# A change to a kernel

A Trainium2 kernel in raw Bass for eight cores. Each change is traced through the code before it is run; then its result is given, and at the end why.

## The inputs

From the reference program:

~~~python
D_MODEL = 1024
BATCH = 8
SEQ = 4096
DEPTH = 1
MLSTM_HEADS = 4
MLSTM_DIM = D_MODEL
MLSTM_HEAD_DIM = MLSTM_DIM // MLSTM_HEADS
MLSTM_CHUNK = 64
CONV_WIDTH = 3
SGU_DIM = D_MODEL
SGU_GROUPS = 8
SGU_GROUP_DIM = SGU_DIM // SGU_GROUPS
SGU_CHUNK = 128
FF_DIM = 4 * D_MODEL
N_BRANCH = 2
N_GATE_ROWS = 4
F_BIAS_LO = 3.0
F_BIAS_HI = 6.0
EPS = 1e-6
IN_SIZES = (2 * MLSTM_DIM, MLSTM_DIM, MLSTM_DIM, SGU_DIM, SGU_DIM, N_BRANCH * D_MODEL, N_GATE_ROWS * MLSTM_HEADS)
D_IN = 2 * MLSTM_DIM + MLSTM_DIM + MLSTM_DIM + SGU_DIM + SGU_DIM + N_BRANCH * D_MODEL + N_GATE_ROWS * MLSTM_HEADS
kernel_name = 'hybrid_mlstm_sgu_block'
def setup_inputs(seed: int = 0) -> dict:
    key = jax.random.key(seed)
    ks = jax.random.split(key, 20)
    D = D_MODEL
    H = MLSTM_HEADS
    nrm = jax.random.normal
    f32 = jnp.float32
    x = nrm(ks[0], (BATCH, SEQ, D), f32)
    c = nrm(ks[1], (BATCH, D), f32)
    w_ada = nrm(ks[2], (DEPTH, D, 6 * D), f32) * (0.5 * D ** -0.5)
    b_ada = 0.01 * nrm(ks[3], (DEPTH, 6 * D), f32)
    norm1_g = 1.0 + 0.01 * nrm(ks[4], (DEPTH, D), f32)
    norm2_g = 1.0 + 0.01 * nrm(ks[5], (DEPTH, D), f32)
    w_in = nrm(ks[6], (DEPTH, D, D_IN), f32) * D ** -0.5
    f_lin = jnp.linspace(F_BIAS_LO, F_BIAS_HI, H, dtype=f32)
    zeros_h = jnp.zeros((H,), f32)
    b_if = jnp.stack([zeros_h, f_lin, zeros_h, f_lin])[None] + 0.1 * nrm(ks[7], (DEPTH, N_GATE_ROWS, H), f32)
    conv_w = nrm(ks[8], (DEPTH, CONV_WIDTH, 2 * MLSTM_DIM), f32) * CONV_WIDTH ** -0.5
    conv_b = 0.01 * nrm(ks[9], (DEPTH, 2 * MLSTM_DIM), f32)
    mh_g = 1.0 + 0.01 * nrm(ks[10], (DEPTH, MLSTM_DIM), f32)
    ln_v_g = 1.0 + 0.01 * nrm(ks[11], (DEPTH, SGU_DIM), f32)
    ln_v_b = 0.01 * nrm(ks[12], (DEPTH, SGU_DIM), f32)
    w_s = nrm(ks[13], (DEPTH, SGU_GROUPS, SGU_CHUNK, SGU_CHUNK), f32) * SGU_CHUNK ** -0.5
    b_s = 1.0 + 0.1 * nrm(ks[14], (DEPTH, SGU_GROUPS, SGU_CHUNK), f32)
    w_out = nrm(ks[15], (DEPTH, D, D), f32) * D ** -0.5
    w1 = nrm(ks[16], (DEPTH, D, FF_DIM), f32) * D ** -0.5
    w2 = nrm(ks[17], (DEPTH, FF_DIM, D), f32) * FF_DIM ** -0.5
    normf_g = 1.0 + 0.01 * nrm(ks[18], (D,), f32)
    return {'x': x, 'c': c, 'w_ada': w_ada, 'b_ada': b_ada, 'norm1_g': norm1_g, 'norm2_g': norm2_g,
            'w_in': w_in, 'b_if': b_if, 'conv_w': conv_w, 'conv_b': conv_b, 'mh_g': mh_g,
            'ln_v_g': ln_v_g, 'ln_v_b': ln_v_b, 'w_s': w_s, 'b_s': b_s, 'w_out': w_out,
            'w1': w1, 'w2': w2, 'normf_g': normf_g}
~~~

## The kernel

This version passes the check below. Parts that the changes do not touch are left out, as marked.

~~~python
import numpy as np
import ml_dtypes
from contextlib import ExitStack
import concourse.bass as bass
import concourse.mybir as mybir
from concourse.bass_utils import run_bass_kernel_spmd
F32 = mybir.dt.float32
BF16 = mybir.dt.bfloat16
ALU = mybir.AluOpType
AF = mybir.ActivationFunctionType
D = 1024
S = 4096
NT = 32
DIN = 8208
EPS = 1e-6
ARENA_WORDS = 52992
ENGS = ["pe", "act", "dve", "pool", "sp"]
class Res:
    __slots__ = ("name", "lw", "rd")
    def __init__(self, name):
        self.name = name
        self.lw = None
        self.rd = []
class DSem:
    __slots__ = ("handle", "n", "last")
    def __init__(self, handle):
        self.handle = handle
        self.n = 0
        self.last = None
class Op:
    __slots__ = ("eng", "fn", "deps", "gid", "seg", "signal", "dsem", "dval", "count", "occ", "lat",
                 "pos", "fin", "nrem", "succ", "rdy", "waits", "is_bar", "line", "soft", "_excl", "rank")
SYNC_LAT = 0.35
class Sched:
    def __init__(self):
        self.all = []
        self.res = {}
        self.seg = 0
        self.by_rank = set()
        self.lead = 0
    def R(self, *key):
        r = self.res.get(key)
        if r is None:
            r = Res(key)
            self.res[key] = r
        return r
    def op(self, eng, fn, reads=(), writes=(), dsem=None, occ=0.3, lat=None):
        o = Op()
        o.eng = eng
        o.fn = fn
        o.gid = len(self.all)
        o.rank = o.gid - self.lead
        o.seg = self.seg
        o.signal = False
        o.dsem = dsem
        o.dval = 0
        o.count = 0
        o.occ = occ
        o.lat = occ if lat is None else lat
        o.is_bar = False
        import sys as _sys
        f_ = _sys._getframe(1)
        while f_.f_code.co_name != "build_program" and f_.f_back is not None and f_.f_code.co_name not in ("chunk_pair", "prep_part", "p2_proj", "ffn1"):
            f_ = f_.f_back
        o.line = f_.f_lineno
        deps = {}
        soft = set()
        hard = set()
        def add(d, is_soft=False):
            if d is not None and d.seg == o.seg:
                deps[d.gid] = d
                (soft if is_soft else hard).add(d.gid)
        excl = [r for r in reads if r.name[0] == "bank" and r not in writes]
        if excl:
            reads = [r for r in reads if r.name[0] != "bank"]
        for r in reads:
            add(r.lw)
        for w in writes:
            add(w.lw)
            for rr in w.rd:
                add(rr)
        for w in excl:
            lw = w.lw
            if lw is not None:
                add(lw, is_soft=(lw.eng == eng and w in getattr(lw, "_excl", ())))
            for rr in w.rd:
                add(rr)
        o._excl = excl
        writes = list(writes) + excl
        if dsem is not None:
            add(dsem.last, is_soft=True)
            dsem.n += 1
            o.dval = 16 * dsem.n
            dsem.last = o
        o.soft = soft - hard
        o.deps = list(deps.values())
        for r in reads:
            if r.rd and r.rd[-1].seg != o.seg:
                r.rd = []
            r.rd.append(o)
        for w in writes:
            w.lw = o
            w.rd = []
        self.all.append(o)
        return o
    def barrier(self):
        self.seg += 1
    def schedule(self):
        import heapq
        nseg = self.seg + 1
        segs = [[] for _ in range(nseg)]
        for o in self.all:
            segs[o.seg].append(o)
        order = {e: [] for e in ENGS}
        for si, ops in enumerate(segs):
            for o in ops:
                o.succ = []
                o.nrem = len(o.deps)
                o.rdy = 0.0
            for o in ops:
                for d in o.deps:
                    d.succ.append(o)
            urgent = si in self.by_rank
            ready = {e: [] for e in ENGS}
# ... lines 125 to 179 left out
        for e in ENGS:
            seen = {}
            for o in order[e]:
# ... lines 183 to 197 left out
                for key, (val, d) in need.items():
                    seen[key] = val
                    if d.dsem is None:
                        d.signal = True
                    o.waits.append(d)
        for e in ENGS:
            c = 0
# ... lines 205 to 209 left out
def build_program(debug=False, stop_after=99):
    nc = bass.Bass("TRN2", target_bir_lowering=False)
    SCH = Sched()
    R = SCH.R
    def din(name, shape, dt=F32):
        return nc.dram_tensor(name, list(shape), dt, kind="ExternalInput").ap()
    x = din("x", [S, D])
    c_b = din("c_b", [128, 8])
    w_ada = din("w_ada", [D, 6 * D])
    b_ada = din("b_ada", [1, 6 * D])
    n1gb = din("n1gb", [128, D])
    n2gp = din("n2gp", [128, 8])
    w_in = din("w_in", [D, DIN])
    bifb = din("bifb", [128, 512])
    cwp = din("cwp", [128, 48])
    cbp = din("cbp", [128, 16])
    mhgb = din("mhgb", [128, D])
    lngb = din("lngb", [128, D])
    lnbb = din("lnbb", [128, D])
    wsT = din("wsT", [128, 1024])
    bsp = din("bsp", [128, 8])
# ... lines 231 to 234 left out
    cmask = din("cmask", [128, 640])
    identb = din("identb", [128, 128], BF16)
    out = nc.dram_tensor("out", [S, D], F32, kind="ExternalOutput").ap()
    sk = "ExternalOutput" if debug else "Internal"
    mod_d = nc.dram_tensor("mod_d", [6 * D], F32, kind=sk).ap()
    mix_d = nc.dram_tensor("mix_d", [S, D], BF16, kind=sk).ap()
    hf_d = [nc.dram_tensor(f"hf{j}_d", [S, 256], F32, kind=sk).ap() for j in range(2)]
    wq_d = [nc.dram_tensor(f"wq{j}_d", [128, 8, 768], BF16, kind=sk).ap() for j in range(4)]
    wg_d = [nc.dram_tensor(f"wg{j}_d", [128, 8, 512], BF16, kind=sk).ap() for j in range(4)]
    mixa_d = nc.dram_tensor("mixa_d", [S, D], BF16, kind=sk).ap()
    x1_d = nc.dram_tensor("x1_d", [S, D], F32, kind=sk).ap()
    es = ExitStack()
    with es:
        arena = es.enter_context(nc.sbuf_tensor("arena", [128, ARENA_WORDS], F32))
        ps_all = es.enter_context(nc.psum_tensor("ps", [128, 4096], F32))[:, :]
        banks = [ps_all[:, i * 512:(i + 1) * 512] for i in range(8)]
        esem = {e: es.enter_context(nc.semaphore(f"sem_{e}")) for e in ENGS}
        nsem = [0]
        def new_dsem():
            nsem[0] += 1
            return DSem(es.enter_context(nc.semaphore(f"dsem{nsem[0]}")))
        ptr = [0]
        def alloc(shape, dt=F32):
            n = 1
            for s_ in shape[1:]:
                n *= s_
            nb = n * (4 if dt == F32 else 2)
            nb = (nb + 31) // 32 * 32
            off = ptr[0]
            ptr[0] += nb
            assert (ptr[0] <= top[0] or off >= top[0]) and ptr[0] <= ARENA_WORDS * 4, ("arena overflow", ptr[0], top[0])
            ap = arena[:, off // 4:(off + nb) // 4]
            if dt != F32:
                ap = ap.bitcast(dt)
            ap = ap[:, 0:n]
            if len(shape) == 3:
                ap = ap.rearrange("p (a b) -> p a b", a=shape[1], b=shape[2])
            return ap
        top = [ARENA_WORDS * 4]
        def alloc_top(shape, dt=F32):
            n = 1
            for s_ in shape[1:]:
                n *= s_
            nb = (n * (4 if dt == F32 else 2) + 31) // 32 * 32
            top[0] -= nb
            save = ptr[0]
            ptr[0] = top[0]
            ap = alloc(shape, dt)
            ptr[0] = save
            return ap
        def bank_bf(i):
            return banks[i][:, :].bitcast(BF16)
        def PB(i):
            return R("bank", i)
        def nfree(ap):
            n = 1
            for s_ in ap.shape[1:]:
                n *= s_
            return n
        def E(eng, fn, reads=(), writes=(), occ=0.3):
            return SCH.op(eng, fn, reads, writes, occ=occ)
        def DMA(q, o_ap, i_ap, reads, writes, sem, **kw):
            if q == "pool":
                sem = new_dsem()
            nbytes = nfree(o_ap) * o_ap.shape[0] * (4 if o_ap.dtype == F32 else 2)
            return SCH.op(q, lambda e, o_ap=o_ap, i_ap=i_ap, kw=kw: e.dma_start(out=o_ap, in_=i_ap, **kw),
                          reads, writes, dsem=sem, occ=0.4 if q == "sp" else 1.5, lat=3.0 + nbytes / (200e3 if q == 'sp' else 120e3))
        def MMG(items, reads, writes):
            def fn(e, items=items):
                ins = None
                for (o_, l_, r_, st, sp) in items:
                    ins = e.matmul(o_, l_, r_, start=st, stop=sp)
                return ins
            t = 0.0
            for (o_, l_, r_, st, sp) in items:
                t += max(64, nfree(r_)) * 0.000417 * (4 if l_.dtype == F32 else 1) + 0.0025
            return SCH.op("pe", fn, reads, writes, occ=t, lat=t + 0.15)
        def TRG(items, reads, writes):
            def fn(e, items=items):
                ins = None
                for (o_, i_) in items:
                    ins = e.transpose(o_, i_, ident)
                return ins
            t = 0.065 * len(items)
            return SCH.op("pe", fn, reads, writes, occ=t, lat=t + 0.15)
        def ACTF(o_, i_, func, reads, writes, eng="act", **kw):
            t = 0.17 + nfree(o_) * 0.000833 + (0.19 if "accum_out" in kw else 0.0)
            t += 0.093 * sum(not isinstance(kw.get(n_, 1.0), float) for n_ in ("scale", "bias"))
            return SCH.op("act", lambda e, o_=o_, i_=i_, func=func, kw=kw: e.activation(o_, i_, func, **kw),
                          reads, writes, occ=t)
        def vcost(eng, o_):
            if eng == "dve":
                return 0.16 if nfree(o_) < 16 else 0.18 + nfree(o_) * 0.00104
            return 0.15 + nfree(o_) * 0.0022
        def TS(eng, o_, i_, s1, s2, op0, op1, reads, writes):
            t = vcost(eng, o_) if eng == "dve" else 0.2 + nfree(o_) * 0.0012
            if op1 is None:
                return E(eng, lambda e, o_=o_, i_=i_: e.tensor_scalar(o_, i_, s1, None, op0), reads, writes, t)
            return E(eng, lambda e, o_=o_, i_=i_: e.tensor_scalar(o_, i_, s1, s2, op0, op1), reads, writes, t)
        def TT(eng, o_, a_, b_, op, reads, writes):
            return E(eng, lambda e, o_=o_, a_=a_, b_=b_, op=op: e.tensor_tensor(o_, a_, b_, op), reads, writes,
                     0.6 if op == ALU.pow else vcost(eng, o_))
        def STT(o_, a_, sc, b_, op0, op1, reads, writes):
            return E("dve", lambda e, o_=o_, a_=a_, sc=sc, b_=b_, op0=op0, op1=op1:
                     e.scalar_tensor_tensor(o_, a_, sc, b_, op0, op1), reads, writes, vcost("dve", o_))
        def RSTD(ve_ap, out_ap, r_in, r_out):
            return TT("pool", out_ap, ve_ap, neghalf[:, 0:1], ALU.pow, [r_in, RC], [r_out])
        csem = new_dsem()
        RC = R("consts")
        ident = alloc([128, 128], BF16)
        cm = alloc([128, 640])
        maskF = cm[:, 0:128]
        maskB = cm[:, 128:256]
        ones = cm[:, 256:384]
        maskFq = cm[:, 384:512]
        maskBq = cm[:, 512:640]
        neghalf = alloc([128, 8])
        cB = alloc([128, 8])
        bifs = alloc([128, 512])
        cws = alloc([128, 48])
        cbs = alloc([128, 16])
        bss = alloc([128, 8])
        n2gs = alloc([128, 8])
        for (dst, src) in [(ident, identb), (cm, cmask), (cB, c_b), (bifs, bifb), (cws, cwp), (cbs, cbp),
                           (bss, bsp), (n2gs, n2gp)]:
            DMA("sp", dst, src, [], [RC], csem)
        E("pool", lambda e: e.memset(neghalf, -0.5), [], [RC])
        hT = alloc([128, 8, S], BF16)
        base_persist = ptr[0]
        def RH(i):
            return R("hT", i)
        cact = alloc([128, 8])
        csig = alloc([128, 8])
        bada_s = alloc([1, 6 * D])
        NW0 = 4
        rowb = [alloc([1, 512]) for _ in range(NW0)]
        wst = [alloc([128, 8, 512]) for _ in range(NW0)]
        wst_sem = [new_dsem() for _ in range(NW0)]
        row_sem = [new_dsem() for _ in range(NW0)]
        DMA("sp", bada_s[0:1, :], b_ada[0:1, :], [], [RC], csem)
        ACTF(cact, cB, AF.Silu, [RC], [R("cact")])
        RMOD = R("mod_d")
        for nb in range(12):
            b = nb % NW0
            DMA("sp", wst[b], w_ada[:, nb * 512:(nb + 1) * 512].rearrange("(kc p) n -> p kc n", p=128),
                [], [R("wst", b)], wst_sem[b])
            MMG([(banks[b][0:1, 0:512], cact[:, kc:kc + 1], wst[b][:, kc, :], kc == 0, kc == 7) for kc in range(8)],
                [R("cact"), R("wst", b)], [PB(b)])
            TT("dve", rowb[b][0:1, :], banks[b][0:1, 0:512], bada_s[0:1, nb * 512:(nb + 1) * 512], ALU.add,
               [PB(b), RC], [R("rowb", b)])
            DMA("sp", mod_d[nb * 512:(nb + 1) * 512].rearrange("(o n) -> o n", o=1), rowb[b][0:1, :],
                [R("rowb", b)], [RMOD], row_sem[b])
        SCH.barrier()
        ptr[0] = base_persist
        wsgu = alloc([128, 8, 3072], BF16)
        wsgu_sem = new_dsem()
        RW = R("lnc")
        RWs = [R("wsgu", 0), R("wsgu", 1)]
        wss = alloc([128, 8, 128], BF16)
        def p2_weight_loads(after):
            DMA("pool", wsgu[:, :, 0:2048], w_in[:, 4096:6144].rearrange("(kc p) n -> p kc n", p=128), after, [RWs[0]], None)
            DMA("pool", wsgu[:, :, 2048:3072], w_in[:, 7168:8192].rearrange("(kc p) n -> p kc n", p=128), after, [RWs[1]], None)
            DMA("pool", wss, wsT.rearrange("p (g q) -> p g q", g=8), after, [R("wss")], None)
        lgs = alloc([128, D])
        lbs = alloc([128, D])
        DMA("sp", lgs, lngb, [], [RW], wsgu_sem)
        DMA("sp", lbs, lnbb, [], [RW], wsgu_sem)
        base_p2w = ptr[0]
        A1b = alloc([128, D])
        B1b = alloc([128, D])
        tln = alloc([128, D])
        n1s = tln
        p1sem = new_dsem()
        DMA("sp", n1s, n1gb, [], [R("p1c")], p1sem)
        DMA("sp", A1b, mod_d[1024:2048].partition_broadcast(128), [RMOD], [R("p1c")], p1sem)
        DMA("sp", B1b, mod_d[0:1024].partition_broadcast(128), [RMOD], [R("p1c")], p1sem)
        STT(A1b, A1b, 1.0, n1s, ALU.add, ALU.mult, [R("p1c")], [R("A1b")])
        NXB = 2
        xb = [alloc([128, D]) for _ in range(NXB)]
        xsem = [new_dsem() for _ in range(NXB)]
        junk = alloc([128, D], BF16)
        ss = alloc([128, 64])
        t1 = [alloc([128, D])]
        xh = [alloc([128, D], BF16)] * 2
        def phase1_tile(i):
            k3, k2 = i % NXB, i % 2
            DMA("sp", xb[k3], x[i * 128:(i + 1) * 128, :], [], [R("xb", k3)], xsem[k3])
            ACTF(junk, xb[k3], AF.Square, [R("xb", k3)], [R("junk"), R("ss", i)], accum_out=ss[:, i:i + 1])
            TS("dve", ss[:, 32 + i:33 + i], ss[:, i:i + 1], 1.0 / D, EPS, ALU.mult, ALU.add, [R("ss", i)], [R("ve", i)])
            RSTD(ss[:, 32 + i:33 + i], ss[:, i:i + 1], R("ve", i), R("rs", i))
            STT(t1[0], xb[k3], ss[:, i:i + 1], A1b, ALU.mult, ALU.mult, [R("xb", k3), R("rs", i), R("A1b")], [R("t1", 0)])
            TT("dve", xh[k2], t1[0], B1b, ALU.add, [R("t1", 0), R("p1c")], [R("xh", 0)])
            TRG([(bank_bf(7)[:, kc * 128:(kc + 1) * 128], xh[k2][:, kc * 128:(kc + 1) * 128]) for kc in range(8)],
                [R("xh", 0), RC], [PB(7)])
            ACTF(hT[:, :, i * 128:(i + 1) * 128], bank_bf(7).rearrange("p (a b) -> p a b", a=8, b=128), AF.Copy,
                 [PB(7)], [RH(i)])
        wg = alloc_top([128, 8, 16], BF16)
        DMA("pool", wg, w_in[:, 8192:8208].rearrange("(kc p) n -> p kc n", p=128), [], [R("wg")], None)
        precast = []
        for h in range(4):
            for j, c0 in enumerate((0, 1024, 2048)):
                precast.append((wq_d[h][:, :, j * 256:(j + 1) * 256], c0 + h * 256, R("wq_d", h, j)))
        for h in range(4):
            for j, c0 in enumerate((3072, 6144)):
                precast.append((wg_d[h][:, :, j * 256:(j + 1) * 256], c0 + h * 256, R("wg_d", h, j)))
        def cast_weights(i):
            if 8 <= i < 8 + len(precast):
                dst, c0, rr = precast[i - 8]
                DMA("pool", dst, w_in[:, c0:c0 + 256].rearrange("(kc p) n -> p kc n", p=128), [R("ss", i)], [rr], None)
        sg = [alloc([128, D])]
        gu = [alloc([128, D]) for _ in range(2)]
        gv = [alloc([128, D]) for _ in range(2)]
        vn = [alloc([128, D], BF16)] * 2
        yb = alloc([128, D])
        mxb = [alloc([128, D], BF16)] * 2
        mxb_sem = [new_dsem()] * 2
        st2 = alloc([128, 32 * 16])
        def RM(i):
            return R("mix_d", i)
        def p2_proj(i):
            for g in range(6):
                MMG([(banks[g][:, 0:512], hT[:, kc, i * 128:(i + 1) * 128], wsgu[:, kc, g * 512:(g + 1) * 512],
                      kc == 0, kc == 7) for kc in range(8)], [RH(i)] + RWs, [PB(g)])
        phase1_tile(0)
        phase1_tile(1)
        p2_weight_loads([R("ss", 1)])
        p2_proj(0)
        for i in range(NT):
            k = i % 2
            sb = i * 16
            if i + 2 < NT:
                phase1_tile(i + 2)
                cast_weights(i + 2)
            def act_u():
                for hh in range(2):
                    cs = slice(hh * 512, (hh + 1) * 512)
                    ACTF(gu[k][:, cs], banks[hh][:, :], AF.Gelu, [PB(hh)], [R("gu", k, hh)])
            def act_v():
                for hh in range(2):
                    cs = slice(hh * 512, (hh + 1) * 512)
                    ACTF(gv[k][:, cs], banks[2 + hh][:, :], AF.Gelu, [PB(2 + hh)], [R("gv", k, hh)])
                    E("dve", lambda e, o_=st2[:, sb + hh * 6:sb + hh * 6 + 6], i_=gv[k][:, cs]: e.bn_stats(o_, i_),
                      [R("gv", k, hh)], [R("st2", i, hh)])
            def act_m():
                for hh in range(2):
                    cs = slice(hh * 512, (hh + 1) * 512)
                    ACTF(sg[0][:, cs], banks[4 + hh][:, :], AF.Sigmoid, [PB(4 + hh)], [R("sg", 0, hh)])
            if i % 2 == 0:
                act_u(); act_v(); act_m()
            else:
                act_m(); act_v(); act_u()
            if i + 1 < NT:
                p2_proj(i + 1)
            E("dve", lambda e, o_=st2[:, sb + 12:sb + 14], i_=st2[:, sb:sb + 12]: e.bn_aggr(o_, i_),
              [R("st2", i, 0), R("st2", i, 1)], [R("mv", i)])
            TS("dve", st2[:, sb + 14:sb + 15], st2[:, sb + 13:sb + 14], EPS, None, ALU.add, None,
               [R("mv", i)], [R("ve2", i)])
            RSTD(st2[:, sb + 14:sb + 15], st2[:, sb + 15:sb + 16], R("ve2", i), R("rs2", i))
            STT(tln, gv[k], st2[:, sb + 12:sb + 13], lgs, ALU.subtract, ALU.mult,
                [R("gv", k, 0), R("gv", k, 1), R("mv", i), RW], [R("tln")])
            STT(vn[k], tln, st2[:, sb + 15:sb + 16], lbs, ALU.mult, ALU.add, [R("tln"), R("rs2", i), RW], [R("vn", 0)])
            for rnd in range(2):
                bk = 6
                MMG([(banks[bk][:, (g8 % 4) * 128:(g8 % 4 + 1) * 128], wss[:, g8, :], vn[k][:, g8 * 128:(g8 + 1) * 128],
                      True, True) for g8 in range(4 * rnd, 4 * rnd + 4)], [R("vn", 0), R("wss")], [PB(bk)])
                for g8 in range(4 * rnd, 4 * rnd + 4):
                    gs = slice(g8 * 128, (g8 + 1) * 128)
                    STT(yb[:, gs], banks[bk][:, (g8 % 4) * 128:(g8 % 4 + 1) * 128], bss[:, g8:g8 + 1], gu[k][:, gs],
                        ALU.add, ALU.mult, [PB(bk), RC, R("gu", k, g8 // 4)], [R("yb", g8)])
            TT("pool", mxb[k], yb, sg[0], ALU.mult,
               [R("yb", g8) for g8 in range(8)] + [R("sg", 0, 0), R("sg", 0, 1)], [R("mxb", 0)])
            DMA("sp", mix_d[i * 128:(i + 1) * 128, :], mxb[k], [R("mxb", 0)], [RM(i)], mxb_sem[k])
        SCH.barrier()
        ptr[0] = base_persist
        if stop_after <= 2:
            return finish(nc, SCH, esem, None)
        gsc = {nm: alloc([128, 128]) for nm in ["uF", "sF", "uB", "sB"]}
        wvi = alloc([128, 256])
        base_heads = ptr[0]
        G = alloc([128, 32, 16])
        SPf = alloc([128, 128])
        SPb = alloc([128, 128])
        tmpe = alloc([128, 128])
        RG = R("gates")
        for i in range(NT):
            MMG([(banks[0][:, i * 16:(i + 1) * 16], hT[:, kc, i * 128:(i + 1) * 128], wg[:, kc, :], kc == 0, kc == 7)
                 for kc in range(8)], [RH(i), R("wg")], [PB(0)])
        TT("dve", G.rearrange("p a b -> p (a b)"), banks[0][:, :], bifs, ALU.add, [PB(0), RC], [RG])
        for (SPx, c0, key) in [(SPf, 4, "SPf"), (SPb, 12, "SPb")]:
            ACTF(tmpe.rearrange("p (a b) -> p a b", a=32, b=4), G[:, :, c0:c0 + 4], AF.Exp, [RG], [R("tmpe")], scale=-1.0)
            ACTF(SPx, tmpe, AF.Ln, [R("tmpe")], [R(key)], bias=1.0)
        MMG([(banks[1][:, 0:128], maskF, SPf, True, True)], [R("SPf"), RC], [PB(1)])
        MMG([(banks[1][:, 128:256], maskB, SPb, True, True)], [R("SPb"), RC], [PB(1)])
        MMG([(banks[1][:, 256:384], ones, SPf, True, True)], [R("SPf"), RC], [PB(1)])
        MMG([(banks[1][:, 384:512], ones, SPb, True, True)], [R("SPb"), RC], [PB(1)])
        RGS = R("gsc")
        ACTF(gsc["sF"], banks[1][:, 256:384], AF.Exp, [PB(1)], [RGS], scale=-1.0)
        ACTF(gsc["sB"], banks[1][:, 384:512], AF.Exp, [PB(1)], [RGS], scale=-1.0)
        TT("dve", tmpe.rearrange("p (a b) -> p a b", a=32, b=4), banks[1][:, 0:128].rearrange("p (a b) -> p a b", a=32, b=4),
           G[:, :, 0:4], ALU.add, [PB(1), RG, R("SPf"), R("SPb")], [R("tmpe")])
        ACTF(gsc["uF"], tmpe, AF.Exp, [R("tmpe")], [RGS])
        TT("dve", tmpe.rearrange("p (a b) -> p a b", a=32, b=4), banks[1][:, 128:256].rearrange("p (a b) -> p a b", a=32, b=4),
           G[:, :, 8:12], ALU.add, [PB(1), RG, RGS], [R("tmpe")])
        ACTF(gsc["uB"], tmpe, AF.Exp, [R("tmpe")], [RGS])
        for ci, nm in enumerate(["F", "B"]):
# ... lines 540 to 546 left out
        ptr[0] = base_heads
        NS = 10
# ... lines 549 to 573 left out
        NSM = 8
        sml = alloc([128, NSM * 8])
        E("pool", lambda e: e.memset(halo, 0.0), [], [R("halo", c_) for c_ in range(4)])
        def RHF(hh_, i):
            return R("hf_d", hh_ % 2, i)
        def load_qkv(h):
            DMA("sp", wqkv, wq_d[h], [R("wq_d", h, j) for j in range(3)], [R("wqkv")], wqkv_sem)
        def load_og(h):
            DMA("sp", wog, wg_d[h], [R("wg_d", h, j) for j in range(2)], [R("wog")], wog_sem)
            DMA("sp", mhs[h % 2], mhgb[:, h * 256:(h + 1) * 256], [], [R("mhs", h % 2)], mhs_sem[h % 2])
        free_slots = list(range(NS))
        slot_of = {}
        BQ = [0, 1]
        BV, BOG, BN, BD = 2, 3, {"F": 4, "B": 5}, 6
        qctr = [0]
        def conv_w(h, ct):
            return (0 if ct < 2 else 8) + h * 2 + (ct % 2)
# ... lines 591 to 602 left out
        def prep_qk(h, b, ct):
# ... lines 604 to 609 left out
            RA = R("acc", a)
# ... lines 611 to 619 left out
            else:
                ACTF(kTb[b % 2][:, ct - 2, :], ac, AF.Silu, [RA, RC], [R("kT", b % 2, ct - 2)], bias=cbs[:, cti:cti + 1])
        def prep_v(h, b, pr):
            sl = slot_of[(h, b)]
            for j in range(2):
# ... lines 625 to 636 left out
        def prep_s(h, b):
# ... lines 638 to 652 left out
            ACTF(ktS[sl].rearrange("p a b -> p (a b)"), bank_bf(BV), AF.Copy, [PB(BV)], [R("kt", sl)])
        def prep_part(h, b, m):
            if m == 0:
                if b == 0:
# ... lines 657 to 708 left out
        def chunk_pair(hF, iF, hB, iB):
# ... lines 710 to 713 left out
            RSM = R("sml", t % NSM)
            if hF is not None:
                recur("F", hF, iF)
            if hB is not None:
                bsl = slice(iB * 128, (iB + 1) * 128)
                k3 = t % 3
                DMA("sp", hfi[k3], hf_d[hB % 2][bsl, :], [RHF(hB, iB)], [R("hfi", k3)], hfi_sem[k3])
# ... lines 721 to 723 left out
                RT = R("tg", k2)
# ... lines 725 to 749 left out
                DMA("sp", hf_d[hF % 2][fsl, :], hfo[k2], [R("hfo", k2)], [RHF(hF, iF)], hfo_sem[k2])
# ... lines 751 to 759 left out
                DMA("sp", mixa_d[bsl, hB * 256:(hB + 1) * 256], mxo[k2], [R("mxo", k2)], [R("mixa_d", iB, hB)], mxo_sem[k2])
# ... lines 761 to 777 left out
        ptr[0] = 0
        if stop_after <= 3:
            return finish(nc, SCH, esem, None)
        ptr[0] = base_persist - 8 * S * 2
        top[0] = ARENA_WORDS * 4
# ... lines 783 to 787 left out
        RWO = R("wo")
        RWF = R("wf")
# ... lines 790 to 803 left out
        DMA("sp", g1s, mod_d[2048:3072].partition_broadcast(128), [RMOD], [RWO], wosem)
        DMA("sp", g2s, mod_d[5120:6144].partition_broadcast(128), [RMOD], [RWF], wfsem)
        DMA("sp", nfs, nfgb, [], [RWF], wfsem)
        DMA("sp", A2p, mod_d[4096:5120].rearrange("(c p) -> p c", p=128), [RMOD], [RWF], wfsem,
            allow_slow_non_contiguous=True)
        DMA("sp", B2p, mod_d[3072:4096].rearrange("(c p) -> p c", p=128), [RMOD], [RWF], wfsem,
            allow_slow_non_contiguous=True)
# ... lines 811 to 822 left out
        def RX1(i):
            return R("x1_d", i)
# ... lines 825 to 828 left out
            DMA("sp", mxi[k3], mix_d[ts_, :], [RM(i)], [R("mxi", k3)], mxi_sem[k3])
            DMA("sp", xi[k3], x[ts_, :], [], [R("xi", k3)], xi_sem[k3])
            DMA("sp", mai[k3], mixa_d[ts_, :], [R("mixa_d", i, hh_) for hh_ in range(4)], [R("mai", k3)], mai_sem[k3])
# ... lines 832 to 842 left out
            DMA("sp", x1_d[ts_, :], x1o[k], [R("x1o", k)], [RX1(i)], x1o_sem[k])
        SCH.barrier()
        ptr[0] = base_p4
# ... lines 846 to 858 left out
        NG = S // 256
        for g in range(NG):
# ... lines 861 to 865 left out
                DMA("sp", xg[kg][:, s_, :], x1_d[ts_, :], [RX1(i)], [R("xg", kg, s_)], xg_sem[kg][s_])
# ... lines 867 to 877 left out
            rh2 = [R("h2T", kg, 0), R("h2T", kg, 1)]
            def ffn1(ft):
                bk = ft % 3
                MMG([(banks[bk][:, 0:256], w1s[:, kc, ft * 128:(ft + 1) * 128], h2T[kg][:, kc, :], kc == 0, kc == 7)
                     for kc in range(8)], rh2 + RW1, [PB(bk)])
# ... lines 883 to 911 left out
                out_ops.append(DMA("sp", out[ts_, :], tf[s_], [R("tf", s_, 0), R("tf", s_, 1)], [R("out", i)], ob_sem[s_]))
        return finish(nc, SCH, esem, out_ops)
def finish(nc, SCH, esem, out_ops):
    order = SCH.schedule()
    def replay(e, h):
        for o in order[e]:
            for d in o.waits:
                if d.dsem is not None:
                    h.wait_ge(d.dsem.handle, d.dval)
                else:
                    h.wait_ge(esem[d.eng], d.count)
            if o.fn is None:
                if o.signal:
                    h.nop().then_inc(esem[e], 1)
                continue
            ins = o.fn(h)
            if o.dsem is not None:
                ins.then_inc(o.dsem.handle, 16)
            elif o.signal:
                ins.then_inc(esem[e], 1)
    with nc.Block() as block:
        @block.tensor
        def _(h):
            replay("pe", h)
        @block.scalar
        def _(h):
            replay("act", h)
        @block.vector
        def _(h):
            replay("dve", h)
        @block.gpsimd
        def _(h):
            replay("pool", h)
        @block.sync
        def _(h):
            replay("sp", h)
    return nc
def host_inputs(b, x, c, w_ada, b_ada, norm1_g, norm2_g, w_in, b_if, conv_w, conv_b, mh_g,
                ln_v_g, ln_v_b, w_s, b_s, w_out, w1, w2, normf_g):
    f = np.float32
    def bc(v):
        return np.ascontiguousarray(np.broadcast_to(np.asarray(v, f).reshape(1, -1), (128, v.size)))
# ... lines 954 to 956 left out
    cm = np.concatenate([mF, mB, np.ones((128, 128), f), mF / 16.0, mB / 16.0], axis=1)
    cw = np.asarray(conv_w[0], f)
    cwp = np.ascontiguousarray(cw.reshape(3, 16, 128).transpose(2, 1, 0).reshape(128, 48))
    cbp = np.ascontiguousarray(np.asarray(conv_b[0], f).reshape(16, 128).T)
# ... lines 961 to 983 left out
def kernel(**inputs):
    inputs = {k: np.asarray(v) for k, v in inputs.items()}
    nc = build_program()
    in_maps = [host_inputs(b, **inputs) for b in range(8)]
    res = run_bass_kernel_spmd(nc, in_maps, core_ids=list(range(8)))
    return np.stack([np.asarray(r["out"], dtype=np.float32) for r in res.results], axis=0)
~~~

## The check

Each version is built for the chip and then run in the instruction-level simulator with its race detector on. The run must end, and the outputs must be finite and agree with the reference within bounds. A version can fail by a data race, a semaphore race, a deadlock, NaN or inf, wrong values, a read of memory that it has not written, or a refusal by the build. The simulator fills memory that was never written with NaN and refuses most reads of bytes that still belong to an earlier tile.

## Change 1, to the kernel above

~~~diff
--- before.py
+++ after.py
@@ -38,6 +38,7 @@
         self.seg = 0
         self.by_rank = set()
         self.lead = 0
+        self.consts = []
     def R(self, *key):
         r = self.res.get(key)
         if r is None:
@@ -60,7 +61,7 @@
         o.is_bar = False
         import sys as _sys
         f_ = _sys._getframe(1)
-        while f_.f_code.co_name != "build_program" and f_.f_back is not None and f_.f_code.co_name not in ("chunk_pair", "prep_part", "p2_proj", "ffn1"):
+        while f_.f_code.co_name != "build_program" and f_.f_back is not None and f_.f_code.co_name not in ("chunk_pair", "prep_part", "p2_proj", "p2_gates", "norm1_a", "norm1_b", "norm1_t", "mod_part", "mod_load", "ffn1"):
             f_ = f_.f_back
         o.line = f_.f_lineno
         deps = {}
@@ -73,6 +74,8 @@
         excl = [r for r in reads if r.name[0] == "bank" and r not in writes]
         if excl:
             reads = [r for r in reads if r.name[0] != "bank"]
+        if any(r.name[0] == "consts" for r in reads):
+            reads = list(reads) + self.consts
         for r in reads:
             add(r.lw)
         for w in writes:
@@ -103,6 +106,16 @@
             w.rd = []
         self.all.append(o)
         return o
+    def alias(self, old, new):
+        prev = []
+        for key in old:
+            r = self.R(*key)
+            prev += ([r.lw] if r.lw is not None else []) + r.rd
+        prev = list({o.gid: o for o in prev}.values())
+        for key in new:
+            r = self.R(*key)
+            assert r.lw is None and not r.rd, key
+            r.rd = list(prev)
     def barrier(self):
         self.seg += 1
     def schedule(self):
@@ -299,7 +312,7 @@
             nbytes = nfree(o_ap) * o_ap.shape[0] * (4 if o_ap.dtype == F32 else 2)
             return SCH.op(q, lambda e, o_ap=o_ap, i_ap=i_ap, kw=kw: e.dma_start(out=o_ap, in_=i_ap, **kw),
                           reads, writes, dsem=sem, occ=0.4 if q == "sp" else 1.5, lat=3.0 + nbytes / (200e3 if q == 'sp' else 120e3))
-        def MMG(items, reads, writes):
+        def MMG(items, reads, writes, share=1):
             def fn(e, items=items):
                 ins = None
                 for (o_, l_, r_, st, sp) in items:
@@ -308,6 +321,7 @@
             t = 0.0
             for (o_, l_, r_, st, sp) in items:
                 t += max(64, nfree(r_)) * 0.000417 * (4 if l_.dtype == F32 else 1) + 0.0025
+            t /= share
             return SCH.op("pe", fn, reads, writes, occ=t, lat=t + 0.15)
         def TRG(items, reads, writes):
             def fn(e, items=items):
@@ -339,7 +353,6 @@
                      e.scalar_tensor_tensor(o_, a_, sc, b_, op0, op1), reads, writes, vcost("dve", o_))
         def RSTD(ve_ap, out_ap, r_in, r_out):
             return TT("pool", out_ap, ve_ap, neghalf[:, 0:1], ALU.pow, [r_in, RC], [r_out])
-        csem = new_dsem()
         RC = R("consts")
         ident = alloc([128, 128], BF16)
         cm = alloc([128, 640])
@@ -355,81 +368,120 @@
         cbs = alloc([128, 16])
         bss = alloc([128, 8])
         n2gs = alloc([128, 8])
-        for (dst, src) in [(ident, identb), (cm, cmask), (cB, c_b), (bifs, bifb), (cws, cwp), (cbs, cbp),
-                           (bss, bsp), (n2gs, n2gp)]:
-            DMA("sp", dst, src, [], [RC], csem)
+        for n, (dst, src) in enumerate([(ident, identb), (cm, cmask), (cB, c_b), (bifs, bifb), (cws, cwp), (cbs, cbp),
+                           (bss, bsp), (n2gs, n2gp)]):
+            SCH.consts.append(R("const", n))
+            DMA("sp", dst, src, [], [R("const", n)], new_dsem())
         E("pool", lambda e: e.memset(neghalf, -0.5), [], [RC])
         hT = alloc([128, 8, S], BF16)
         base_persist = ptr[0]
         def RH(i):
             return R("hT", i)
-        cact = alloc([128, 8])
-        csig = alloc([128, 8])
-        bada_s = alloc([1, 6 * D])
-        NW0 = 4
-        rowb = [alloc([1, 512]) for _ in range(NW0)]
-        wst = [alloc([128, 8, 512]) for _ in range(NW0)]
-        wst_sem = [new_dsem() for _ in range(NW0)]
-        row_sem = [new_dsem() for _ in range(NW0)]
-        DMA("sp", bada_s[0:1, :], b_ada[0:1, :], [], [RC], csem)
-        ACTF(cact, cB, AF.Silu, [RC], [R("cact")])
+        SCH.by_rank.add(SCH.seg)
         RMOD = R("mod_d")
-        for nb in range(12):
-            b = nb % NW0
-            DMA("sp", wst[b], w_ada[:, nb * 512:(nb + 1) * 512].rearrange("(kc p) n -> p kc n", p=128),
-                [], [R("wst", b)], wst_sem[b])
-            MMG([(banks[b][0:1, 0:512], cact[:, kc:kc + 1], wst[b][:, kc, :], kc == 0, kc == 7) for kc in range(8)],
-                [R("cact"), R("wst", b)], [PB(b)])
-            TT("dve", rowb[b][0:1, :], banks[b][0:1, 0:512], bada_s[0:1, nb * 512:(nb + 1) * 512], ALU.add,
-               [PB(b), RC], [R("rowb", b)])
-            DMA("sp", mod_d[nb * 512:(nb + 1) * 512].rearrange("(o n) -> o n", o=1), rowb[b][0:1, :],
-                [R("rowb", b)], [RMOD], row_sem[b])
-        SCH.barrier()
-        ptr[0] = base_persist
-        wsgu = alloc([128, 8, 3072], BF16)
-        wsgu_sem = new_dsem()
-        RW = R("lnc")
-        RWs = [R("wsgu", 0), R("wsgu", 1)]
+        G = alloc_top([128, 32, 16])
+        wsgu = [alloc([128, 8, 512], BF16) for _ in range(6)]
         wss = alloc([128, 8, 128], BF16)
-        def p2_weight_loads(after):
-            DMA("pool", wsgu[:, :, 0:2048], w_in[:, 4096:6144].rearrange("(kc p) n -> p kc n", p=128), after, [RWs[0]], None)
-            DMA("pool", wsgu[:, :, 2048:3072], w_in[:, 7168:8192].rearrange("(kc p) n -> p kc n", p=128), after, [RWs[1]], None)
-            DMA("pool", wss, wsT.rearrange("p (g q) -> p g q", g=8), after, [R("wss")], None)
         lgs = alloc([128, D])
         lbs = alloc([128, D])
-        DMA("sp", lgs, lngb, [], [RW], wsgu_sem)
-        DMA("sp", lbs, lnbb, [], [RW], wsgu_sem)
-        base_p2w = ptr[0]
         A1b = alloc([128, D])
         B1b = alloc([128, D])
-        tln = alloc([128, D])
-        n1s = tln
-        p1sem = new_dsem()
-        DMA("sp", n1s, n1gb, [], [R("p1c")], p1sem)
-        DMA("sp", A1b, mod_d[1024:2048].partition_broadcast(128), [RMOD], [R("p1c")], p1sem)
-        DMA("sp", B1b, mod_d[0:1024].partition_broadcast(128), [RMOD], [R("p1c")], p1sem)
-        STT(A1b, A1b, 1.0, n1s, ALU.add, ALU.mult, [R("p1c")], [R("A1b")])
-        NXB = 2
+        NXB = 3
         xb = [alloc([128, D]) for _ in range(NXB)]
         xsem = [new_dsem() for _ in range(NXB)]
-        junk = alloc([128, D], BF16)
+        xh = [alloc([128, D], BF16) for _ in range(2)]
         ss = alloc([128, 64])
-        t1 = [alloc([128, D])]
-        xh = [alloc([128, D], BF16)] * 2
-        def phase1_tile(i):
-            k3, k2 = i % NXB, i % 2
-            DMA("sp", xb[k3], x[i * 128:(i + 1) * 128, :], [], [R("xb", k3)], xsem[k3])
-            ACTF(junk, xb[k3], AF.Square, [R("xb", k3)], [R("junk"), R("ss", i)], accum_out=ss[:, i:i + 1])
+        st2 = alloc([128, 4 * 16])
+        wg = alloc([128, 8, 16], BF16)
+        cact = alloc([128, 8])
+        bada = alloc([128, 512])
+        row = alloc([128, 512])
+        wst = alloc([128, 8, 512])
+        base_mod = ptr[0]
+        bsem = new_dsem()
+        msem = new_dsem()
+        wasem = [new_dsem() for _ in range(8)]
+        wst2 = wst.rearrange("p a b -> p (a b)")
+        wad = [wsgu[4 + j].bitcast(F32).rearrange("p a b -> p (a b)") for j in range(2)]
+        wad += [wst2[:, 0:2048], wst2[:, 2048:4096]] + [alloc([128, 2048]) for _ in range(4)]
+        n1s = lgs
+        for j in range(4):
+            DMA("sp", bada[32 * j:32 * j + 1, :], b_ada[0:1, j * 512:(j + 1) * 512], [], [R("bada")], new_dsem())
+        ACTF(cact, cB, AF.Silu, [RC], [R("cact")])
+        def load_x(i):
+            DMA("sp", xb[i % NXB], x[i * 128:(i + 1) * 128, :], [], [R("xb", i % NXB)], xsem[i % NXB])
+        for kc in range(8):
+            DMA("sp", wad[kc], w_ada[kc * 128:(kc + 1) * 128, 0:2048], [], [R("wad", kc)], wasem[kc])
+            if kc == 1:
+                load_x(0)
+                DMA("sp", n1s, n1gb, [], [R("lgs")], msem)
+        load_x(1)
+        def p2_weight_loads():
+            for n, g in enumerate((2, 3, 0, 1, 4, 5)):
+                c0 = 4096 + g * 512 if g < 4 else 7168 + (g - 4) * 512
+                DMA("pool", wsgu[g], w_in[:, c0:c0 + 512].rearrange("(kc p) n -> p kc n", p=128),
+                    [R("wad", 4)] if n == 0 else [], [R("wsgu", g)], None)
+                if n == 2:
+                    DMA("pool", wss, wsT.rearrange("p (g q) -> p g q", g=8), [], [R("wss")], None)
+                    DMA("pool", wg, w_in[:, 8192:8208].rearrange("(kc p) n -> p kc n", p=128), [], [R("wg")], None)
+        for kc in range(8):
+            MMG([(banks[0][32 * j:32 * j + 1, 0:512], cact[:, kc:kc + 1], wad[kc][:, j * 512:(j + 1) * 512], kc == 0, kc == 7)
+                 for j in range(4)], [R("cact"), R("wad", kc)], [PB(0)], share=3)
+            if kc == 4:
+                for j in range(2):
+                    SCH.alias([("wad", j)], [("wsgu", 4 + j)])
+                p2_weight_loads()
+        lnsem = new_dsem()
+        for j in range(4):
+            pr = slice(32 * j, 32 * j + 1)
+            TT("dve", row[pr, :], banks[0][pr, :], bada[pr, :], ALU.add, [PB(0), R("bada")], [R("row", j)])
+            MMG([(banks[1 + j][:, 0:512], ones[pr, 0:128], row[pr, :], True, True)], [R("row", j), RC], [PB(1 + j)])
+        for j in range(2):
+            cs = slice(j * 512, (j + 1) * 512)
+            ACTF(B1b[:, cs], banks[1 + j][:, :], AF.Copy, [PB(1 + j)], [R("B1b")])
+            STT(A1b[:, cs], banks[3 + j][:, :], 1.0, n1s[:, cs], ALU.add, ALU.mult, [PB(3 + j), R("lgs")], [R("A1b")])
+        DMA("sp", lgs, lngb, [R("B1b"), R("A1b")], [R("lgs")], lnsem)
+        DMA("sp", lbs, lnbb, [], [R("lbs")], new_dsem())
+        def norm1_a(i):
+            k3 = i % NXB
+            ACTF(xh[i % 2], xb[k3], AF.Square, [R("xb", k3)], [R("xh", i % 2), R("ss", i)], accum_out=ss[:, i:i + 1])
             TS("dve", ss[:, 32 + i:33 + i], ss[:, i:i + 1], 1.0 / D, EPS, ALU.mult, ALU.add, [R("ss", i)], [R("ve", i)])
             RSTD(ss[:, 32 + i:33 + i], ss[:, i:i + 1], R("ve", i), R("rs", i))
-            STT(t1[0], xb[k3], ss[:, i:i + 1], A1b, ALU.mult, ALU.mult, [R("xb", k3), R("rs", i), R("A1b")], [R("t1", 0)])
-            TT("dve", xh[k2], t1[0], B1b, ALU.add, [R("t1", 0), R("p1c")], [R("xh", 0)])
+        def norm1_b(i):
+            k3, k2 = i % NXB, i % 2
+            e = "dve" if i == 0 else "pool"
+            ACTF(xb[k3], xb[k3], AF.Copy, [R("xb", k3), R("rs", i)], [R("xb", k3)], scale=ss[:, i:i + 1])
+            TT(e, xb[k3], xb[k3], A1b, ALU.mult, [R("xb", k3), R("A1b")], [R("xb", k3)])
+            TT(e, xh[k2], xb[k3], B1b, ALU.add, [R("xb", k3), R("B1b")], [R("xh", k2)])
+        def norm1_t(i):
+            k2 = i % 2
             TRG([(bank_bf(7)[:, kc * 128:(kc + 1) * 128], xh[k2][:, kc * 128:(kc + 1) * 128]) for kc in range(8)],
-                [R("xh", 0), RC], [PB(7)])
+                [R("xh", k2), RC], [PB(7)])
             ACTF(hT[:, :, i * 128:(i + 1) * 128], bank_bf(7).rearrange("p (a b) -> p a b", a=8, b=128), AF.Copy,
                  [PB(7)], [RH(i)])
-        wg = alloc_top([128, 8, 16], BF16)
-        DMA("pool", wg, w_in[:, 8192:8208].rearrange("(kc p) n -> p kc n", p=128), [], [R("wg")], None)
+        norm1_a(0)
+        load_x(2)
+        norm1_a(1)
+        norm1_b(0)
+        norm1_t(0)
+        norm1_b(1)
+        norm1_t(1)
+        norm1_a(2)
+        load_x(3)
+        SCH.alias([("wad", kc) for kc in range(2, 8)],
+                  [("sg", k, hh) for k in range(2) for hh in range(2)] + [("gu", k, hh) for k in range(2) for hh in range(2)]
+                  + [("gv", k, hh) for k in range(2) for hh in range(2)] + [("vn", k) for k in range(2)]
+                  + [("mxb",), ("wst",)])
+        ptr[0] = base_mod
+        gu = [alloc([128, D]) for _ in range(2)]
+        gv = [alloc([128, D]) for _ in range(2)]
+        sg = [alloc([128, D]) for _ in range(2)]
+        vn = [alloc([128, D], BF16) for _ in range(2)]
+        mxb = [alloc([128, D], BF16)] * 2
+        mxb_sem = [new_dsem()] * 2
+        bh = alloc([128, 8])
+        TS("dve", wss, wss, 0.5, None, ALU.mult, None, [R("wss")], [R("wss")])
+        TS("dve", bh, bss, 0.5, None, ALU.mult, None, [RC], [R("bh")])
         precast = []
         for h in range(4):
             for j, c0 in enumerate((0, 1024, 2048)):
@@ -441,85 +493,97 @@
             if 8 <= i < 8 + len(precast):
                 dst, c0, rr = precast[i - 8]
                 DMA("pool", dst, w_in[:, c0:c0 + 256].rearrange("(kc p) n -> p kc n", p=128), [R("ss", i)], [rr], None)
-        sg = [alloc([128, D])]
-        gu = [alloc([128, D]) for _ in range(2)]
-        gv = [alloc([128, D]) for _ in range(2)]
-        vn = [alloc([128, D], BF16)] * 2
-        yb = alloc([128, D])
-        mxb = [alloc([128, D], BF16)] * 2
-        mxb_sem = [new_dsem()] * 2
-        st2 = alloc([128, 32 * 16])
+        wst_sem = new_dsem()
+        b2sem = new_dsem()
+        rowsem = new_dsem()
+        def mod_load(n):
+            c0 = 2048 + n * 512
+            DMA("sp", wst, w_ada[:, c0:c0 + 512].rearrange("(kc p) n -> p kc n", p=128), [R("ss", 3 + 3 * n)], [R("wst")], wst_sem)
+            for j in range(4):
+                DMA("sp", bada[32 * j:32 * j + 1, 0:128], b_ada[0:1, c0 + j * 128:c0 + (j + 1) * 128], [], [R("bada")], b2sem)
+        def mod_part(n):
+            c0 = 2048 + n * 512
+            MMG([(banks[6][32 * j:32 * j + 1, 0:128], cact[:, kc:kc + 1], wst[:, kc, j * 128:(j + 1) * 128], kc == 0, kc == 7)
+                 for kc in range(8) for j in range(4)], [R("cact"), R("wst")], [PB(6)], share=3)
+            for j in range(4):
+                pr = slice(32 * j, 32 * j + 1)
+                TT("dve", row[pr, 0:128], banks[6][pr, 0:128], bada[pr, 0:128], ALU.add,
+                   [PB(6), R("bada")], [R("row", j)])
+                DMA("sp", mod_d[c0 + j * 128:c0 + (j + 1) * 128].rearrange("(o n) -> o n", o=1), row[pr, 0:128],
+                    [R("row", j)], [RMOD], rowsem)
         def RM(i):
             return R("mix_d", i)
+        RG = R("gates")
         def p2_proj(i):
-            for g in range(6):
-                MMG([(banks[g][:, 0:512], hT[:, kc, i * 128:(i + 1) * 128], wsgu[:, kc, g * 512:(g + 1) * 512],
-                      kc == 0, kc == 7) for kc in range(8)], [RH(i)] + RWs, [PB(g)])
-        phase1_tile(0)
-        phase1_tile(1)
-        p2_weight_loads([R("ss", 1)])
+            for g in (2, 3, 0, 1, 4, 5):
+                MMG([(banks[g][:, 0:512], hT[:, kc, i * 128:(i + 1) * 128], wsgu[g][:, kc, :],
+                      kc == 0, kc == 7) for kc in range(8)], [RH(i), R("wsgu", g)], [PB(g)])
+        def p2_gates(i):
+            MMG([(banks[6][:, 0:16], hT[:, kc, i * 128:(i + 1) * 128], wg[:, kc, :], kc == 0, kc == 7)
+                 for kc in range(8)], [RH(i), R("wg")], [PB(6)])
+            TT("dve", G[:, i, :], banks[6][:, 0:16], bifs[:, i * 16:(i + 1) * 16], ALU.add, [PB(6), RC], [RG])
         p2_proj(0)
         for i in range(NT):
             k = i % 2
-            sb = i * 16
+            sb = (i % 4) * 16
             if i + 2 < NT:
-                phase1_tile(i + 2)
-                cast_weights(i + 2)
-            def act_u():
-                for hh in range(2):
-                    cs = slice(hh * 512, (hh + 1) * 512)
-                    ACTF(gu[k][:, cs], banks[hh][:, :], AF.Gelu, [PB(hh)], [R("gu", k, hh)])
-            def act_v():
-                for hh in range(2):
-                    cs = slice(hh * 512, (hh + 1) * 512)
-                    ACTF(gv[k][:, cs], banks[2 + hh][:, :], AF.Gelu, [PB(2 + hh)], [R("gv", k, hh)])
-                    E("dve", lambda e, o_=st2[:, sb + hh * 6:sb + hh * 6 + 6], i_=gv[k][:, cs]: e.bn_stats(o_, i_),
-                      [R("gv", k, hh)], [R("st2", i, hh)])
-            def act_m():
-                for hh in range(2):
-                    cs = slice(hh * 512, (hh + 1) * 512)
-                    ACTF(sg[0][:, cs], banks[4 + hh][:, :], AF.Sigmoid, [PB(4 + hh)], [R("sg", 0, hh)])
-            if i % 2 == 0:
-                act_u(); act_v(); act_m()
-            else:
-                act_m(); act_v(); act_u()
+                norm1_b(i + 2)
+            if i + 3 < NT:
+                norm1_a(i + 3)
+                cast_weights(i + 3)
+            if i + 4 < NT:
+                load_x(i + 4)
+            for hh in range(2):
+                cs = slice(hh * 512, (hh + 1) * 512)
+                ACTF(gv[k][:, cs], banks[2 + hh][:, :], AF.Gelu, [PB(2 + hh)], [R("gv", k, hh)])
+                E("dve", lambda e, o_=st2[:, sb + hh * 6:sb + hh * 6 + 6], i_=gv[k][:, cs]: e.bn_stats(o_, i_),
+                  [R("gv", k, hh)], [R("st2", i % 4, hh)], 0.7)
+            for hh in range(2):
+                cs = slice(hh * 512, (hh + 1) * 512)
+                ACTF(gu[k][:, cs], banks[hh][:, :], AF.Gelu, [PB(hh)], [R("gu", k, hh)])
+            for hh in range(2):
+                cs = slice(hh * 512, (hh + 1) * 512)
+                ACTF(sg[k][:, cs], banks[4 + hh][:, :], AF.Tanh, [PB(4 + hh)], [R("sg", k, hh)], scale=0.5)
+            p2_gates(i)
             if i + 1 < NT:
                 p2_proj(i + 1)
+            if i % 3 == 1 and i < 24:
+                mod_load(i // 3)
+            if i % 3 == 0 and 3 <= i < 27:
+                mod_part(i // 3 - 1)
             E("dve", lambda e, o_=st2[:, sb + 12:sb + 14], i_=st2[:, sb:sb + 12]: e.bn_aggr(o_, i_),
-              [R("st2", i, 0), R("st2", i, 1)], [R("mv", i)])
+              [R("st2", i % 4, 0), R("st2", i % 4, 1)], [R("mv", i % 4)])
             TS("dve", st2[:, sb + 14:sb + 15], st2[:, sb + 13:sb + 14], EPS, None, ALU.add, None,
-               [R("mv", i)], [R("ve2", i)])
-            RSTD(st2[:, sb + 14:sb + 15], st2[:, sb + 15:sb + 16], R("ve2", i), R("rs2", i))
-            STT(tln, gv[k], st2[:, sb + 12:sb + 13], lgs, ALU.subtract, ALU.mult,
-                [R("gv", k, 0), R("gv", k, 1), R("mv", i), RW], [R("tln")])
-            STT(vn[k], tln, st2[:, sb + 15:sb + 16], lbs, ALU.mult, ALU.add, [R("tln"), R("rs2", i), RW], [R("vn", 0)])
+               [R("mv", i % 4)], [R("ve2", i % 4)])
+            RSTD(st2[:, sb + 14:sb + 15], st2[:, sb + 15:sb + 16], R("ve2", i % 4), R("rs2", i % 4))
+            rgv = [R("gv", k, 0), R("gv", k, 1)]
+            STT(gv[k], gv[k], st2[:, sb + 12:sb + 13], lgs, ALU.subtract, ALU.mult, rgv + [R("mv", i % 4), R("lgs")], rgv)
+            STT(vn[k], gv[k], st2[:, sb + 15:sb + 16], lbs, ALU.mult, ALU.add, rgv + [R("rs2", i % 4), R("lbs")], [R("vn", k)])
+            if i + 2 < NT:
+                norm1_t(i + 2)
             for rnd in range(2):
-                bk = 6
-                MMG([(banks[bk][:, (g8 % 4) * 128:(g8 % 4 + 1) * 128], wss[:, g8, :], vn[k][:, g8 * 128:(g8 + 1) * 128],
-                      True, True) for g8 in range(4 * rnd, 4 * rnd + 4)], [R("vn", 0), R("wss")], [PB(bk)])
+                MMG([(banks[6][:, (g8 % 4) * 128:(g8 % 4 + 1) * 128], wss[:, g8, :], vn[k][:, g8 * 128:(g8 + 1) * 128],
+                      True, True) for g8 in range(4 * rnd, 4 * rnd + 4)], [R("vn", k), R("wss")], [PB(6)])
                 for g8 in range(4 * rnd, 4 * rnd + 4):
                     gs = slice(g8 * 128, (g8 + 1) * 128)
-                    STT(yb[:, gs], banks[bk][:, (g8 % 4) * 128:(g8 % 4 + 1) * 128], bss[:, g8:g8 + 1], gu[k][:, gs],
-                        ALU.add, ALU.mult, [PB(bk), RC, R("gu", k, g8 // 4)], [R("yb", g8)])
-            TT("pool", mxb[k], yb, sg[0], ALU.mult,
-               [R("yb", g8) for g8 in range(8)] + [R("sg", 0, 0), R("sg", 0, 1)], [R("mxb", 0)])
-            DMA("sp", mix_d[i * 128:(i + 1) * 128, :], mxb[k], [R("mxb", 0)], [RM(i)], mxb_sem[k])
+                    STT(gu[k][:, gs], banks[6][:, (g8 % 4) * 128:(g8 % 4 + 1) * 128], bh[:, g8:g8 + 1], gu[k][:, gs],
+                        ALU.add, ALU.mult, [PB(6), R("bh"), R("gu", k, g8 // 4)], [R("gu", k, g8 // 4)])
+            ryb = [R("gu", k, 0), R("gu", k, 1)]
+            rsg = [R("sg", k, 0), R("sg", k, 1)]
+            STT(mxb[k], sg[k], 1.0, gu[k], ALU.add, ALU.mult, ryb + rsg, [R("mxb")])
+            DMA("sp", mix_d[i * 128:(i + 1) * 128, :], mxb[k], [R("mxb")], [RM(i)], mxb_sem[k])
         SCH.barrier()
         ptr[0] = base_persist
+        top[0] = ARENA_WORDS * 4
         if stop_after <= 2:
             return finish(nc, SCH, esem, None)
         gsc = {nm: alloc([128, 128]) for nm in ["uF", "sF", "uB", "sB"]}
         wvi = alloc([128, 256])
         base_heads = ptr[0]
-        G = alloc([128, 32, 16])
         SPf = alloc([128, 128])
         SPb = alloc([128, 128])
         tmpe = alloc([128, 128])
-        RG = R("gates")
-        for i in range(NT):
-            MMG([(banks[0][:, i * 16:(i + 1) * 16], hT[:, kc, i * 128:(i + 1) * 128], wg[:, kc, :], kc == 0, kc == 7)
-                 for kc in range(8)], [RH(i), R("wg")], [PB(0)])
-        TT("dve", G.rearrange("p a b -> p (a b)"), banks[0][:, :], bifs, ALU.add, [PB(0), RC], [RG])
+        SCH.by_rank.add(SCH.seg)
         for (SPx, c0, key) in [(SPf, 4, "SPf"), (SPb, 12, "SPb")]:
             ACTF(tmpe.rearrange("p (a b) -> p a b", a=32, b=4), G[:, :, c0:c0 + 4], AF.Exp, [RG], [R("tmpe")], scale=-1.0)
             ACTF(SPx, tmpe, AF.Ln, [R("tmpe")], [R(key)], bias=1.0)
~~~

### Trace

1. The hunks in order.
 - `Sched` gains `consts`. A reader of `consts` also reads every `("const", n)`.
 - `alias` copies old owners into the `rd` lists of new names.
 - `MMG` gains `share`, which alters only modelled time.
 - The constants get one resource and one semaphore each, and `csem` goes.
 - The first barrier and the twelve-step modulation loop go. Segment 0 now holds modulation and phases 1 and 2, and it is added to `by_rank`.
 - `G` moves to the top. `wsgu` becomes six tiles. `wad[0..7]` overlay `wsgu[4..5]`, `wst` and fresh space after `base_mod`.
 - Modulation rows are computed at partitions 0/32/64/96 of bank 0 and broadcast through banks 1 to 4.
 - Norm 1 splits into `norm1_a/b/t`, with three `xb` and two `xh`.
 - `ptr[0] = base_mod`, then `gu`, `gv`, `sg`, `vn`, `mxb` and `bh` are laid over `wad[4..7]`.
 - `mod_load`/`mod_part` compute the remaining 4096 modulation values in the loop. Gates go through bank 6. Sigmoid becomes tanh with halves.

2. Space in bytes.
 - Persistent: 256+2560+32+32+2048+192+64+32+32 = 5248, plus `hT` 65536 = 70784.
 - `wsgu` 49152 gives 119936; `wss` 2048 gives 121984; `lgs, lbs, A1b, B1b` 16384 give 138368.
 - `xb` 12288 and `xh` 4096 give 154752; `ss`, `st2`, `wg` (256 each) give 155520.
 - `cact` 32, `bada` 2048 and `row` 2048 give 159648; `wst` 16384 gives `base_mod` = 176032.
 - Four `wad` of 8192 give 208800. The top is 211968 − 2048 = 209920. It fits by 1120.

3. Does the constants change lose a wait? A reader of `RC` takes `RC.lw` (the `neghalf` memset) and the eight `const` DMAs, each with its own semaphore. `bifs`, `bss` and `ident` are all waited for through `reads = list(reads) + self.consts`. Closed.

4. Are four groups open in bank 0 legal? The outputs are `banks[0][32 * j:32 * j + 1, 0:512]`, one per quadrant, each with start at kc 0. The Trainium skill's PSUM page says `has_written` is cleared per bank and quadrant, so the clears do not meet. The broadcast takes K=1 from `ones[pr, 0:128]` and `row[pr, :]`, both starting at 32j, which the TensorE page allows, 96 included. Every element of banks 1 to 4 is written before it is read. Whether the builder derives position 96 by itself is not shown.

5. `wsgu[4..5]` over `wad[0..1]`: each is 8192 bytes. The alias runs at kc == 4, after the kc 0 and kc 1 matmuls exist, so `("wsgu", 4)` and `("wsgu", 5)` inherit the DMA and its reader. Closed by `SCH.alias([("wad", j)], [("wsgu", 4 + j)])`.

6. `n1s = lgs`: the reload with `lngb` writes `("lgs")` and reads `A1b`, whose last writer is the j=1 STT, itself behind j=0. Closed.

7. Norm rotation.
 - Before the loop, tiles 0 and 1 are complete, `norm1_a(2)` is done and `load_x(3)` fills `xb[0]`.
 - Trip 0: `norm1_b(2)` writes `xh[0]`; `norm1_a(3)` writes `xh[1]`, whose reader `norm1_t(1)` is recorded; `load_x(4)` fills `xb[1]`, last used by `norm1_b(1)`.
 - Trip 10: `norm1_b(12)` uses `xb[0]`/`xh[0]`, `norm1_a(13)` uses `xb[1]`/`xh[1]`, and `load_x(14)` takes `xb[2]`, last used by tile 11.
 - Trip 29: `norm1_b(31)` and `norm1_t(31)` are the last. Names match slots throughout.

8. Modulation in the loop. Loads come at i=1,4,...,22 (n 0 to 7), parts at i=3,6,...,24 (n 0 to 7). Part 7 covers `mod_d` 5632 to 6143. Later reads begin at 2048, so every byte read is written. `bada`, `row` and `wst` carry their names on each access. The bank 6 users all name `PB(6)`.

9. Gate arithmetic: 0.5·(1+tanh(z/2)) is the sigmoid. The half sits in both `wss` and `bh`, so the product agrees. `G[:, i, :]` is written for all 32 tiles before the barrier.

10. The overlay over `wad[4..7]`, offsets from `base_mod`: `gu` 0–8191, `gv` 8192–16383, `sg` 16384–24575, `vn` 24576–28671, `mxb` 28672–30719, `bh` 30720–30751. `wad[7]` occupies 24576–32767. So `bh` is bytes 6144–6175 of `wad[7]`, which are columns 1536–1543, the start of the j=3 slice.

11. Which names inherit the owners of `wad`? The alias list has `sg`, `gu`, `gv`, `vn`, `("mxb",)` and `("wst",)`. `("bh",)` is absent. The writer is `TS("dve", bh, bss, 0.5, None, ALU.mult, None, [RC], [R("bh")])`. Its dependencies are the eight constant DMAs and the memset only. Nothing connects it to `DMA("sp", wad[kc], ...)` for kc 7 or to the kc 7 matmul that reads these bytes.

12. Could Vector queue order save it? If `bh` were issued after `TT("dve", row[pr, :], banks[0][pr, :], ...)`, that TT waits for the last bank 0 matmul, which has read `wad[7]`, and the order would follow. The body of `schedule` is partly left out. What is printed has `nrem`, `rdy` and per-engine `ready` lists, so instructions are ordered by readiness. `bh` is ready once the constants land, at a few modelled microseconds. The row TTs need eight 1 MiB loads, about 8 us each in the model's latency, so Vector has nothing earlier to do. Rank picks among ready instructions, and `bh` and `wss` have no ready rival. `bh` is thus likely placed before the row TTs.

13. Consequence: the Vector write of `bh` and the sync-queue DMA write of `wad[7]` touch the same 32 bytes of each partition with no semaphore between them. If the DMA lands last, `bh` holds modulation weights and the group bias is wrong. If `bh` lands between, the kc 7 matmul reads it. Either way the detector meets two unordered accesses first.

14. Other overlay members: `wst` inherits `wad[2]` and `wad[3]`. `cact`, `bada` and `row` lie below `base_mod`. `bh` is the only uncovered tile.

15. Weighing: the missing `bh` in the alias list is a fault in the graph. It becomes a race unless the hidden scheduler holds Vector in program order. The 96 start is a small build risk. Forecast: a data race on the bytes shared by `bh` and `wad[7]`, ahead of any wrong value.

Verdict before the run: it fails with a data race (chance of passing: 22 in 100).

### Result

The version failed with a data race.

~~~text
RaceCondition: Single-core race (core 0)
WRITE(arena) without proper synchronization with prior op WRITE(arena) which is DVE instruction #1, but this WRITE is only synchronized with DVE instructions through #0. The current op is SDMA packets on HWDGE queue of SP (qSPDynamicHW) engines 0,1,2,3,4,5,6,7,8,9,10,11,12,13,14,15 (#19 on engine 0).
Prior Instruction I-22114 : DVE TensorScalarPtr out=[dt.float32@arena_set+51688:[[52992, 128], [1, 8]]] in=[dt.float32@arena_set+1296:[[52992, 128], [1, 8]], 0.5] op0=AluOpType.mult reverse0=False op1=AluOpType.bypass reverse1=False apply_transpose=False is_tensor_scalar_addr=False is_scalar_tensor_tensor=False is_tensor_tensor_scan=False negate_second_output=False 
Current Instruction I-31948 :  SP DMACopy out=[dt.float32@arena_set+50152:[[52992, 128], [1, 2048]]] in=[dt.float32@w_ada_set+5505024:[[6144, 128], [1, 2048]]] queue=qSPDynamicHW mode=Copy oob_is_err=True cce_op=AluOpType.bypass single_packet=False ant_dge_precooked=True  update:S[dsem21]+=16
~~~

## Trying a fix

Step 11 found it. Word 51688 of the prior DVE write is byte 206752, `base_mod` + 30720, so `bh`; word 50152 starts `wad[7]`, and `w_ada` offset 5505024 is row 896, kc 7. `bh` must inherit `wad`'s owners through the second alias.

~~~diff
--- before.py
+++ after.py
@@ -472,5 +472,5 @@
                   [("sg", k, hh) for k in range(2) for hh in range(2)] + [("gu", k, hh) for k in range(2) for hh in range(2)]
                   + [("gv", k, hh) for k in range(2) for hh in range(2)] + [("vn", k) for k in range(2)]
-                  + [("mxb",), ("wst",)])
+                  + [("mxb",), ("wst",), ("bh",)])
         ptr[0] = base_mod
         gu = [alloc([128, D]) for _ in range(2)]
~~~

The first operation on `bh` is its write, so the list copied into its `rd` makes that write wait for the kc 7 load and the matmul that reads it. No earlier operation names `bh`, so the assertion in `alias` holds, and the added edges point only backwards. No space changes. The remaining risk is a later fault, in the modulation loop or in left-out phases, which the early stop hid. Chance of passing: 82 in 100.

The patched version passed the check.

The run confirms that the added name orders the `bh` write and that no second fault showed in the check; the patched version was not run on a chip. The patch cures the fault. It also makes `bh` wait for the `wsgu[2]` load, a recorded reader of `wad[4]`, and gives up computing `bh` ahead of the kc 7 matmul. "`bh` must inherit" is too strong: 32 bytes outside every `wad` would do, with 1120 spare.

## Why change 1 failed

Within one segment nothing orders an overlay by its bytes: `op` adds dependencies from names and from a shared DMA semaphore, not from addresses. The writer of a tile laid over old bytes must come after the uses by the old owners, through its name in the list given to `alias` or through another chain of dependencies; `bh` had neither. Before the change, `SCH.barrier()` stood between modulation and the tiles that reused its space, and `bh` did not exist.

On a chip the fault would do harm: with the load landing last, `bh` holds `w_ada` values and the group bias is wrong, and no wait in the failing version excludes that.

The trace in hindsight. The forecast of a data race was right. Steps 10, 11 and 13 decided it.

Step 12 is false in "Vector has nothing earlier to do": the `TS` of `norm1_a(0)` needs only the `xb[0]` load and the square, not bank 0. That "`bh` and `wss` have no ready rival" is not shown: whether that `TS` is ready beside either depends on the left-out lines. When the `wss` `TS` is ready is not shown: its Pool load names no dependency of its own, and its place in the Pool queue is set by the left-out body of `schedule`.

Step 12 also rested on that left-out body; the message settles that `bh` went early. The partition 96 doubt of step 4 is in the patched version too and did not stop it in the simulator; on a chip, not run.

To carry over. Where new tiles are laid over old ones within one segment and a hand-kept alias list orders them, compare every allocation after the pointer reset with that list, the small ones too, and check that each writer is ordered after the old owners, by the list or by another chain of waits.
